# A change to a kernel

A Trainium2 kernel in raw Bass. Each change is traced through the code before it is run; then its result is given, and at the end why.

## The inputs

From the reference program:

~~~python
D_MODEL = 2048
BATCH = 1
SEQ = 256
DEPTH = 2
A_WIDTH = D_MODEL // 2
B_WIDTH = D_MODEL - A_WIDTH
A_GROUPS = 8
A_GROUP_DIM = A_WIDTH // A_GROUPS
CHUNK = 128
CONV_WIDTH = 3
ATTN_HEAD_DIM = 128
ATTN_HEADS = D_MODEL // ATTN_HEAD_DIM
DILATED_BRANCHES = ((128, 1), (512, 4), (2048, 16))
ATTN_BLOCK = 128
ROPE_THETA = 10000.0
FFN_DIM = 4 * D_MODEL
N_EVEN = (DEPTH + 1) // 2
N_ODD = DEPTH // 2
RMS_EPS = 1e-6
LN_EPS = 1e-5
ROPE_DIM = 64
Q_BLOCK = 128
NORM_EPS = 1e-6
NEG_INF = -1e30
DA_HEADS = 4
DA_QK_DIM = 64
DA_V_DIM = 128
DA_WIDTH = DA_HEADS * DA_V_DIM
DA_SUBLN_EPS = 1e-5
SW_HEADS = 16
SW_KV_HEADS = 2
SW_HEAD_DIM = 64
SW_WINDOW = 128
SW_WIDTH = SW_HEADS * SW_HEAD_DIM
SW_KV_WIDTH = SW_KV_HEADS * SW_HEAD_DIM
MLA_HEADS = 4
MLA_NOPE_DIM = 128
MLA_ROPE_DIM = 64
MLA_V_DIM = 128
MLA_Q_RANK = 512
MLA_KV_RANK = 512
MLA_WIDTH = MLA_HEADS * MLA_V_DIM
D_MIX = DA_WIDTH + SW_WIDTH + MLA_WIDTH
D_IN = 5952
_drawn_inputs = setup_inputs
def setup_inputs(seed=0):
    out = dict(first_inputs(seed))
    for name, value in second_inputs(seed + 1).items():
        if name != "x":
            out[name + "_2"] = value
    return out
def setup_inputs(seed=0):
    import zlib
    import numpy as np
    out = dict(_drawn_inputs(seed))
    spreads = {}
    factors = {'pre_norm_w_2': 3.189,
     'post_norm_w_2': 4.845,
     'diff_lambda_q1_2': 3.382,
     'diff_lambda_k1_2': 3.653,
     'diff_lambda_q2_2': 8.0,
     'diff_lambda_k2_2': 4.761,
     'diff_subln_w_2': 8.0,
     'sink_logits_2': 7.836,
     'mla_q_norm_w_2': 8.0,
     'mla_kv_norm_w_2': 8.0}
    for name, (base, spread) in spreads.items():
        noise = np.random.default_rng([zlib.crc32(name.encode()), seed]).standard_normal(out[name].shape)
        drawn = base * np.exp(spread * noise) if base else spread * noise
        out[name] = jnp.asarray(drawn.astype(out[name].dtype))
    for name, factor in factors.items():
        out[name] = (out[name] * factor).astype(out[name].dtype)
    return out
~~~

## The kernel

This version passes the check below. Parts that the changes do not touch are left out, as marked.

~~~python
import math
import numpy as np
import concourse.bass as bass
from concourse import mybir
from contextlib import ExitStack
F32 = mybir.dt.float32
F32R = mybir.dt.float32r
I32 = mybir.dt.int32
ACT = mybir.ActivationFunctionType
ALU = mybir.AluOpType
AXIS_X = mybir.AxisListType.X
P = 128
TOKENS = 256
TB = TOKENS // P
D = 2048
KB = D // P
UNITS = 16
LAYERS = 2
A_BLOCKS = 8
WIDE = 4 * P
# ... lines 21 to 33 left out
N_LATENT = 8
N_MLA = 2 * MLA_HEADS
N_LAYER2 = N_DA + N_KV + N_SW + N_LATENT + N_MLA + N_OUT
# ... lines 37 to 53 left out
NORM_EPS = 1e-6
# ... lines 55 to 58 left out
LATENT = 4
# ... lines 60 to 64 left out
KV_NORM = Q_NORM + LAYERS * LATENT
SUBLN = KV_NORM + LAYERS * LATENT
# ... lines 67 to 73 left out
def build(nc, stream, x_t, x_rows, columns, gains_post, lambdas, w_spatial, b_spatial, positions, tables, out):
    ctx = ExitStack()
    with ctx:
# ... lines 77 to 79 left out
        def sem(name):
            if name not in sems:
                sems[name] = ctx.enter_context(nc.semaphore(name))
            return sems[name]
# ... lines 84 to 89 left out
        xs = sb("xs", [P, KB, 2, TOKENS], F32R)
# ... lines 91 to 97 left out
        with nc.sbuf_tensor("latent", [P, 2 * LATENT, 2, TOKENS], F32R) as latent:
# ... lines 99 to 116 left out
        scaled = sb("scaled", [P, 2, TOKENS])
        source = sb("source", [P, 2, TOKENS])
        squares = sb("squares", [P, WIDE])
        step = sb("step", [P, 2, TOKENS])
        latent_sq = step
# ... lines 122 to 125 left out
        turned = sb("turned", [P, TOKENS])
# ... lines 127 to 174 left out
        product_done, summed = sem("product_done"), sem("summed")
        def column(i):
            return col[:, i:i + 1]
        def latent_gain(l, i):
            return column((Q_NORM if i < LATENT else KV_NORM - LATENT) + i + LATENT * l)
# ... lines 180 to 225 left out
        def _(pe):
# ... lines 227 to 233 left out
            def product(c, s, x, units=UNITS, hooks=None, bank=None, freed=None, order=None, flip=False, first=True,
                        last=True):
                order = order or list(range(units))
                first_of[0] = None if flip or not first else order[0]
                def high_pass():
                    pe.wait_ge(high_ready, c + 1)
                    for kt in order:
                        if hooks and kt in hooks:
                            hooks[kt]()
                        mm = high_unit(s, kt, x, bank, flip and kt == order[-1])
                    return mm
                def low_pass():
                    pe.wait_ge(low_ready, c + 1)
                    for kt in order:
                        mm = low_unit(s, kt, x, not flip and last and kt == order[-1], flip and kt == order[0], bank)
                    return mm
                pe.wait_ge(summed, at(c - 3) if freed is None else freed)
                if flip:
                    low_pass()
                    mm = high_pass()
                else:
                    high_pass()
                    mm = low_pass()
                mm.then_inc(product_done, 1)
# ... lines 258 to 339 left out
            def out_section(c0, m, split0, pairs, first_free, out0, order=NATURAL, hooks=None, last=True):
# ... lines 341 to 344 left out
                for g in range(GROUPS):
                    c, banks = c0 + 4 * g, pairs[g % 2]
                    if g < 2:
                        pe.wait_ge(summed, c0 if g else first_free)
# ... lines 349 to 365 left out
            def input_group(c, n, banks, out0):
# ... lines 367 to 377 left out
                one_half(c, 0, 0, xs, banks, ready=first(0))
                one_half(c + 1, 1, 0, xs, banks, ready=first(0), hooks={third: lambda: turn_rows(m, 2)})
                one_half(c, 0, 1, xs, banks, ready=first(1), hooks={fourth: lambda: turn_rows(m, 3)}, low_last=False)\
                    .then_inc(product_done, 1)
                one_half(c + 1, 1, 1, xs, banks, ready=first(1), low_last=False,
                         hooks={4: lambda: turn_rows(m, 4), 8: lambda: turn_rows(m, 5)}).then_inc(product_done, 1)
                parts_apart(c + 2, 2, xs, banks, second,
                            hooks={8: lambda: (turn_rows(m, 6), turn_rows(m, 7))})
                parts_apart(c + 3, 3, xs, banks, second)
            def column_sums(part, first, last):
                for n in range(TB):
                    mm = nc.tensor.matmul(extra[:, TOKENS + n:TOKENS + n + 1], part[:, n * P:(n + 1) * P],
                                          ones[:, 0:1], start=(first and n == 0), stop=last, skip_group_check=True)
                return mm
# ... lines 392 to 427 left out
            def mlp_section(c0, split0, n, r, m, off, out0):
# ... lines 429 to 435 left out
                for q in range(FFN_QUARTERS):
# ... lines 437 to 439 left out
                    for j in range(KT_WIDE if q == 0 else 0, KB):
                        s, hooks = j % 4, None
                        if q == 0 and j == KT_WIDE:
                            hooks = {12: lambda: spread(r)}
                        if q == 0 and j == KT_WIDE + 1:
                            hooks = {2: turn_up}
                        freed = None
                        if q == 0 and j < KT_WIDE + 2:
                            pe.wait_ge(sem("rows_out"), before + FINAL_GROUPS)
                            freed = c
                        if q and j < 4:
                            pe.wait_ge(sem("rows_out"), before + TB * (GROUPS - 1) + (TB if s > 1 else 0))
                            freed = c - KB
                        product(c + j, s, xs, bank=(s + off) % 4, freed=freed, hooks=hooks,
                                flip=s % 2 == 1 and (q > 0 or j > 7))
                    c = c + KB
                    out_section(c, m, split0 + KB * q, ((off, off + 1), (2 - off, 3 - off)), c - 2,
                                out0 + FINAL_GROUPS * q, last=q == FFN_QUARTERS - 1)
            for i, (a, b) in enumerate(FIRST_PIECES):
                last = b == KT_WIDE
                wide_high(0, 0, 0, xs, 0, units=range(a, b), high=None if last else (sem("first_high"), i + 1), xs_base=0)
                mm = wide_low(0, 0, 0, xs, 0, units=range(a, b), low=None if last else (sem("first_low"), i + 1))
            mm.then_inc(product_done, 1)
            for i in range(1, 4):
                wide_product(i, i, i, xs, 0, xs_base=0)
            wide_product(4, 0, 0, xs, 2)
# ... lines 466 to 474 stand in the diff
                pe.wait_ge(sem("av_staged"), j + 1)
                pe.wait_ge(sem("mix_read"), at(j))
                for n in range(TB):
                    mm = nc.tensor.matmul(head_out[:, n * P:(n + 1) * P], v_nat[:, n, :], spatial[:, j],
                                          start=True, stop=True, skip_group_check=True)
                mm.then_inc(sem("mix_done"), 1)
            def gating(j, first):
                c = A_BLOCKS + 4 * j
                if first:
                    pe.wait_ge(sem("av_copied"), TB)
                product(c, 0, xs)
                if first:
                    pe.wait_ge(sem("spatial_ready"), 1)
                product(c + 1, 1, xs, flip=True)
                if first:
                    pe.wait_ge(sem("av_copied"), 2 * TB)
                product(c + 2, 2, xs)
                product(c + 3, 3, xs, hooks={4: lambda: mix(j)}, flip=True)
            gating(0, True)
            for j in range(1, A_BLOCKS):
                gating(j, False)
            out_section(C_OUT0, 0, 0, ((0, 1), (2, 3)), C_OUT0 - 2, 0, MIX0_ORDER)
            mlp_section(C_MLP0, 16, 1, 1, 1, 2, FINAL_GROUPS)
# ... lines 498 to 503 left out
            for i in range(HEADS // 4):
# ... lines 505 to 509 left out
                else:
                    pe.wait_ge(summed, c - 2)
                    for j in range(4):
                        wide_product(c + j, j, j, xs, 2 - off)
# ... lines 514 to 520 left out
                for g in range(4):
# ... lines 522 to 524 left out
                    product(cq, s, xs, bank=(s + off) % 4)
# ... lines 526 to 529 left out
                    product(cq + 1, s + 1, xs, bank=(s + 1 + off) % 4, hooks={0: lambda: spread(2)} if hd == 0 else None)
# ... lines 531 to 537 left out
            for l in range(LAYERS):
                c0, u0, o0, v0, r0 = C_LAYER2 + N_LAYER2 * l, 16 + 28 * l, 16 + 16 * l, l, 4 + 7 * l
# ... lines 540 to 569 left out
                for hd in range(DA_HEADS):
                    for j in range(3):
# ... lines 572 to 576 left out
                        product(c, p % 4, xs, bank=query_banks.get(p, p % 4), freed=freed,
                                hooks={0: lambda: spread(r0)} if p == 1 else None)
# ... lines 579 to 587 left out
                product(c, 0, xs)
                product(c + 1, 1, xs)
                diff_turns(hd)
                diff_out(hd - 1)
                product(c + 2, 2, xs, units=UNITS // 2, last=False)
                diff_weigh(hd)
                product(c + 3, 3, xs[:, UNITS // 2:], units=UNITS // 2, bank=2, first=False)
                def window_turns(b):
                    for j in range(2):
                        turn_prob(u0 + 8 + 2 * b + j, j)
                def window_weigh(b):
                    for j in range(2):
                        a = j * (P // 2)
                        weigh(u0 + 8 + 2 * b + j, j, vw_nat, o0 + DA_HEADS + b, part=(a, a + P // 2))
                def window(i, first):
                    for g in range(2):
                        b, c = 2 * i + g, c0 + N_DA + N_KV + 4 * i + 2 * g
                        lone = first and g == 0
                        product(c, 2 * g, xs, hooks={10: lambda: turn_value(v0, o0 + DA_HEADS)} if lone else None)
                        product(c + 1, 2 * g + 1, xs, hooks={13: lambda: diff_out(DA_HEADS - 1)} if lone
                                else {14: lambda: window_turns(b - 1)})
                        if not lone:
                            window_weigh(b - 1)
                        def ready():
                            pe.wait_ge(sem("rotated"), rot0 + 11 + b)
                        for j in range(2):
                            a = j * (P // 2)
                            scores(u0 + 8 + 2 * b + j, j, [(q_t[a:a + P // 2, :], kw_t[a:a + P // 2, :])], ready)
                window(0, True)
# ... lines 617 to 628 stand in the diff
                    product(c + i, i % 4, xs, hooks=hooks.get(i))
                    if i == 1:
                        window_weigh(SW_BLOCKS - 1)
                    if i == LATENT:
                        latent_stat(0)
                def latent_products(c, s, where, base, freed, hook=None):
                    pe.wait_ge(high_ready, c + 1)
                    pe.wait_ge(*freed)
                    pe.wait_ge(sem("latent_ready"), 2 * LATENT * (l + 1))
                    for m in range(len(where)):
                        for kt in range(LATENT):
                            w = w_high[:, s, (LATENT * m + kt) * P:(LATENT * m + kt + 1) * P]
                            for part in range(2):
                                nc.tensor.matmul(where[m], w, latent[:, base[m] + kt, part, :],
                                                 start=(m % 2 == 0 and kt == 0 and part == 0), stop=False,
                                                 skip_group_check=True)
                    if hook:
                        hook()
                    pe.wait_ge(low_ready, c + 1)
                    for m in range(len(where)):
                        for kt in range(LATENT):
                            w = w_low[:, s, (LATENT * m + kt) * P:(LATENT * m + kt + 1) * P]
                            mm = nc.tensor.matmul(where[m], w, latent[:, base[m] + kt, 0, :], start=False,
                                                  stop=(kt == LATENT - 1), skip_group_check=True)
                    mm.then_inc(product_done, 1)
                def halves(*banks):
                    return [acc[b][:, a:a + TOKENS] for b in banks for a in (0, TOKENS)]
                def latent_values(c, s, banks, hook):
                    pe.wait_ge(high_ready, c + 1)
                    for a in range(LATENT):
                        for part in (0, 1):
                            for n in range(TB):
                                wide_unit(w_high, s, latent, LATENT + a, a, part, n, banks[n], a == 0 and part == 0, False)
                    hook()
                    pe.wait_ge(low_ready, c + 1)
                    for a in range(LATENT):
                        for n in range(TB):
                            mm = wide_unit(w_low, s, latent, LATENT + a, a, 0, n, banks[n], False, a == LATENT - 1)
                    mm.then_inc(product_done, 1)
                def mla_scores(first):
                    for hd in (first, first + 1):
                        def ready():
                            pe.wait_ge(sem("rotated"), rot0 + 19 + hd // 2)
                            pe.wait_ge(sem("nope_ready"), MLA_HEADS * l + hd + 1)
                        scores(u0 + 24 + hd, hd % 2, [(mla_q[hd % 2], mla_k[hd % 2]),
                                                      (mla_qr[hd // 2], kr_pair[:, hd % 2, :])], ready)
                def mla_turns(first):
                    for hd in (first, first + 1):
                        turn_prob(u0 + 24 + hd, hd % 2)
# ... lines 678 to 686 stand in the diff
                pe.wait_ge(sem("nope_ready"), MLA_HEADS * l + 2)
                product(c + 4, 0, xs, bank=2, freed=c + 2)
                mla_turns(0)
                latent_products(c + 5, 1, halves(0, 1), (0, LATENT, 0, LATENT),
                                (sem("v_four_ready"), TB * (HEADS // 4 + 2 * l + 2)), lambda: mla_weigh(0))
                product(c + 6, 2, xs, bank=3, freed=c + 2, hooks={4: lambda: mla_weigh(1), 15: lambda: mla_scores(2)})
                product(c + 7, 3, xs, bank=2, freed=c + 5)
                mla_turns(2)
                out_section(c + N_MLA, 4 + l, 160 + KB * l, ((0, 1), (2, 3)), c + N_MLA - 1, out0 + FINAL_GROUPS, hooks={
                    0: {4: lambda: mla_weigh(2)}, 1: {2: lambda: mla_weigh(3)}})
        @block.scalar
        def _(act):
            def high(c, s, units=UNITS):
                act.wait_ge(landed[s], (c - s) * 4 + 16)
                nc.scalar.activation(w_high[:, s, 0:units * P], raw[:, s, 0:units * P], ACT.Copy)\
                    .then_inc(high_ready, 1)
            def ahead(c, s, units=UNITS):
                high(c + AHEAD, (s + AHEAD) % 4, units)
            def post_square(m, g, n, src):
                act.wait_ge(sem("post_squared"), at(FINAL_GROUPS * m + TB * g + n))
                nc.scalar.activation(squares[:, :], src, ACT.Square, accum_out=post_sums[:, n, g:g + 1])\
                    .then_inc(sem("post_squared"), 1)
            def passage(m, c, last_sum, gain_read):
                def turn(k):
# ... lines 711 to 714 left out
                    for b in range(KT_WIDE):
                        kt = KT_WIDE * j + b
                        nc.scalar.activation(xs[:, kt, 0, rows(n)], turn_banks[k % 3][:, b * P:(b + 1) * P], ACT.Copy,
                                             scale=column(G_PRE + KB * (m + 1) + kt)).then_inc(sem("xs_high"), 1)
                def pre_square(k):
# ... lines 720 to 722 left out
                    nc.scalar.activation(squares[:, :], h[:, n, wide_cols(j)], ACT.Square,
# ... lines 724 to 769 left out
            def mlp_section(c0, src0, m, out0, after_first=None):
                for q in range(FFN_QUARTERS):
                    c = c0 + 2 * KB * q
                    if q == 0:
                        high(c + 5, 1)
                        act.wait_ge(summed, c + KT_WIDE)
# ... lines 776 to 807 left out
            def swap(rot, c, s, half, to=swapped, free=None):
                act.wait_ge(summed, c + 1)
# ... lines 810 to 833 left out
            nc.scalar.activation(squares[:, 0:TB], minus_half[:, :], ACT.Copy)
            act.wait_ge(sem("columns_landed"), 16)
            for i, (a, b) in enumerate(INPUT_PIECES):
                act.wait_ge(sem(f"x_landed_{i}"), 16)
                for kt in range(a, b):
                    nc.scalar.activation(xs[:, kt, 0, :], x_in[:, kt, :], ACT.Copy, scale=column(G_PRE + kt))\
# ... lines 840 to 933 left out
            for l in range(LAYERS):
                c0, u0, o0, v0 = C_LAYER2 + N_LAYER2 * l, 16 + 28 * l, 16 + 16 * l, l
                rot0, gate0, src0, done0, r0 = 32 + 20 * l, 16 * l, 144 + 16 * l, 16 + 24 * l, 4 + 7 * l
                def gate_tanh(g):
                    act.wait_ge(sem("gate_scaled"), gate0 + g + 1)
# ... lines 939 to 983 left out
                        b, c = 2 * i + g, c0 + N_DA + N_KV + 4 * i + 2 * g
                        lone = first and g == 0
                        ahead(c, 2 * g)
                        swap(rot0 + 10 + b, c, 2 * g, 32)
                        if not lone:
                            window_copies(b - 1)
                        ahead(c + 1, 2 * g + 1)
                        gate_tanh(DA_HEADS + b)
                        if lone:
                            split_high(src0 + DA_HEADS - 1, DA_HEADS - 1, 0)
                        for j in range(2):
                            exp_scores(u0 + 8 + 2 * b + j, j, sink=column(SINK + 16 * l + 8 * j + b))
                        if not lone:
                            split_high(src0 + DA_HEADS + b - 1, DA_HEADS + b - 1, 0)
                window(0, True)
                for i in range(1, SW_BLOCKS // 2):
                    window(i, False)
                c = c0 + N_DA + N_KV + N_SW
                for i in range(N_LATENT):
                    if i == 1:
                        window_copies(SW_BLOCKS - 1)
                    ahead(c + i, i % 4, 2 * LATENT if i == N_LATENT - 2 else UNITS)
                    act.wait_ge(sem("latent_scaled"), N_LATENT * l + i + 1)
# ... lines 1007 to 1016 stand in the diff
                        split_high(src0 + 11, 11, 0)
                c = c + N_LATENT
                ahead(c, 0)
                gate_tanh(12)
                for pair in range(2):
                    act.wait_ge(product_done, c + 2)
                    act.wait_ge(sem("rot_sin"), rot0 + 18 + pair)
                    if pair:
                        act.wait_ge(sem("qr_cos"), l + 1)
                    exchange(acc[1][:, pair * TOKENS:(pair + 1) * TOKENS], 32)
                ahead(c + 1, 1)
                ahead(c + 2, 2)
                ahead(c + 3, 3)
                exp_scores(u0 + 24, 0)
                exp_scores(u0 + 25, 1)
                copy_four(HEADS // 4 + 2 * l + 1, (0, 1), r0 + 6, c + 4, done0 + DA_HEADS)
                ahead(c + 4, 0)
                gate_tanh(13)
                copy_prob(u0 + 24, 0)
                copy_prob(u0 + 25, 1)
                ahead(c + 5, 1)
                split_high(src0 + 12, 12, 0)
                split_high(src0 + 13, 13, 0)
# ... lines 1040 to 1052 left out
        def _(pool):
# ... lines 1054 to 1062 left out
            pool.wait_ge(sem("spatial_landed"), 16)
            nc.gpsimd.affine_select(out=spatial[:, :, :], in_=spatial[:, :, :], compare_op=ALU.is_ge, fill=0.0, base=0,
                                    pattern=[[0, A_BLOCKS], [1, P]], channel_multiplier=-1)\
                .then_inc(sem("spatial_ready"), 1)
            pool.wait_ge(sem("av_var_ready"), 1)
            nc.gpsimd.tensor_tensor(av_root, av_var, minus_half[:, :], ALU.pow).then_inc(sem("av_root_ready"), 1)
            def post_roots(m):
                for n in range(TB):
                    pool.wait_ge(sem("post_mean_ready"), TB * m + n + 1)
                    nc.gpsimd.tensor_tensor(post_root[:, n:n + 1], post_mean[:, n:n + 1], minus_half[:, n:n + 1], ALU.pow)\
                        .then_inc(sem("post_root_ready"), 1)
            for m in range(3):
                post_roots(m)
                root(m + 1, "spread_done", m + 1)
            for l in range(LAYERS):
                post_roots(3 + l)
                root(4 + 7 * l, "spread_done", 4 + 3 * l)
                root(5 + 7 * l, "spread_done", 5 + 3 * l)
                for hd in range(1, DA_HEADS):
                    root(5 + 7 * l + hd, "out_read", 16 + 16 * l + hd)
                for k in range(2):
                    first = N_LATENT * l + LATENT * k
                    if l or k:
                        pool.wait_ge(sem("latent_counted"), 2 * l + k)
# ... lines 1087 to 1096 stand in the diff
                        root(9 + 7 * l, "out_read", 16 + 16 * l + DA_HEADS)
            post_roots(NORMS - 1)
        @block.vector
        def _(dve):
            V = nc.vector
            def low(c, s, units=UNITS):
                dve.wait_ge(high_ready, c + 1)
                V.tensor_tensor(w_low[:, s, 0:units * P], raw[:, s, 0:units * P], w_high[:, s, 0:units * P],
                                ALU.subtract).then_inc(low_ready, 1)
            def ahead(c, s, units=UNITS):
                low(c + AHEAD, (s + AHEAD) % 4, units)
            def sum_halves(c, s, bank=None, count=1):
                dve.wait_ge(product_done, c + 1)
                V.tensor_reduce(y[:, s % 2, :],
                                acc[s if bank is None else bank][:, :].rearrange("p (a t) -> p t a", a=2),
                                AXIS_X, ALU.add)\
                    .then_inc(summed, count)
            def scale_by(to, c, s, scale, done):
                dve.wait_ge(summed, c + 1)
                V.tensor_tensor(to, y[:, s % 2, :], scale, ALU.mult).then_inc(sem(done), 1)
            def mean(r, count, eps, stat_sem, value):
                dve.wait_ge(sem(stat_sem), value)
                dve.wait_ge(sem("root_ready"), at(r))
                V.tensor_scalar(mean_of, extra[:, TOKENS:TOKENS + TB], 1.0 / count, eps, ALU.mult, ALU.add)\
                    .then_inc(sem("mean_ready"), 1)
# ... lines 1122 to 1125 left out
            def post_mean_of(m, n):
# ... lines 1127 to 1129 left out
                V.scalar_tensor_tensor(out=post_mean[:, n:n + 1], in0=post_sums[:, n, GROUPS - 1:GROUPS], scalar=1.0 / D,
                                       in1=post_part[:, n:n + 1], op0=ALU.mult, op1=ALU.add)\
                    .then_inc(sem("post_mean_ready"), 1)
            def post_part_of(m):
                dve.wait_ge(sem("post_squared"), FINAL_GROUPS * m + TB * (GROUPS - 1))
                V.tensor_reduce(post_three, post_sums[:, :, 0:GROUPS - 1], AXIS_X, ALU.add)\
                    .then_inc(sem("post_three_ready"), 1)
                dve.wait_ge(sem("post_three_ready"), m + 1)
                V.tensor_scalar(post_part, post_three, 1.0 / D, NORM_EPS, ALU.mult, ALU.add)\
# ... lines 1139 to 1144 left out
            def add_rows(m, k, ready):
# ... lines 1146 to 1150 left out
                V.scalar_tensor_tensor(out=h[:, n, wide_cols(j)], in0=branch[:, n, wide_cols(j)],
                                       scalar=post_root[:, n:n + 1], in1=h[:, n, wide_cols(j)], op0=ALU.mult, op1=ALU.add)\
                    .then_inc(sem("h_ready"), 1)
            def passage(m, r, c, last_rows, ready, sum_rows=None):
                norm = m + 1
                def add(k):
                    add_rows(m, k, ready)
                def xs_low(k):
                    n, j = TURNS[k]
                    dve.wait_ge(sem("xs_high"), inputs_at(norm, k))
                    for b in range(KT_WIDE):
                        kt = KT_WIDE * j + b
                        V.scalar_tensor_tensor(out=xs[:, kt, 1, rows(n)], in0=turn_banks[k % 3][:, b * P:(b + 1) * P],
                                               scalar=column(G_PRE + KB * norm + kt), in1=xs[:, kt, 0, rows(n)],
# ... lines 1165 to 1169 left out
                add(0)
                add(1)
                if sum_rows:
# ... lines 1173 to 1177 left out
                    add(2)
                else:
# ... lines 1180 to 1182 left out
                    add(2)
                    low(c + 1, 1)
                add(3)
                xs_low(2)
                add(4)
                xs_low(3)
                add(5)
                low(c + 2, 2)
                xs_low(4)
                add(6)
                xs_low(5)
                add(7)
# ... lines 1195 to 1197 left out
                V.tensor_copy(unused, minus_half[:, :]).then_inc(summed, KB)
                dve.wait_ge(sem("pre_squared"), FINAL_GROUPS * (m + 1))
                V.tensor_reduce(pre_total, pre_sums, AXIS_X, ALU.add).then_inc(sem("pre_summed"), 1)
                dve.wait_ge(sem("pre_summed"), m + 1)
                dve.wait_ge(sem("root_ready"), r)
                V.tensor_scalar(mean_of, pre_total, 1.0 / D, NORM_EPS, ALU.mult, ALU.add).then_inc(sem("mean_ready"), 1)
# ... lines 1204 to 1227 left out
            def mlp_section(c0, split0, up0, m, r, off, out0, next_r):
                def rows_summed(q, g, n):
# ... lines 1230 to 1233 left out
                    else:
                        V.tensor_tensor(part, part, bank[:, :], ALU.add).then_inc(sem("rows_out"), 1)
# ... lines 1236 to 1243 left out
                for n in range(TB):
                    V.tensor_scalar(v_four[:, n, :], acc[2 - off + n][:, :], root_of[:, n:n + 1], 0.0, ALU.mult, ALU.max)\
                        .then_inc(*((summed, KT_WIDE) if n else (sem("source_ready"), KT_WIDE)))
                low(c0 + 5, 1)
                low(c0 + 6, 2)
                for q in range(FFN_QUARTERS):
# ... lines 1250 to 1270 left out
                    if q < FFN_QUARTERS - 1:
# ... lines 1272 to 1281 left out
                        V.tensor_copy(unused, minus_half[:, :]).then_inc(summed, KB)
# ... lines 1283 to 1308 left out
            def rotate_cos(c, s, table):
                dve.wait_ge(summed, c + 1)
                V.tensor_tensor(scaled[:, 0, :], y[:, s % 2, :], table[:, 0, :], ALU.mult).then_inc(sem("rot_cos"), 1)
            def rotate(rot, cos, table, to, free):
                dve.wait_ge(sem("swapped_ready"), rot + 1)
                V.tensor_tensor(turned[:, :], swapped[:, :], table[:, 1, :], ALU.mult).then_inc(sem("rot_sin"), 1)
# ... lines 1315 to 1317 left out
                V.tensor_tensor(to[:, :], scaled[:, 0, :], turned[:, :], ALU.add).then_inc(sem("rotated"), 1)
            def mask_max(u, bank, mask, scale, neg_sink=None):
                dve.wait_ge(sem("scores_done"), u + 1)
                dve.wait_ge(sem("prob_turned"), at(u - 1))
                V.scalar_tensor_tensor(out=prob[:, bank, :], in0=score[bank][:, 0:COLS], scalar=scale, in1=mask,
                                       op0=ALU.mult, op1=ALU.add).then_inc(sem("masked"), 1)
# ... lines 1324 to 1331 left out
            def normalise(u, bank, sink=None):
                dve.wait_ge(sem("exp_ready"), 2 * u + 2)
                if sink is not None:
                    dve.wait_ge(sem("sink_ready"), sink + 1)
                    V.tensor_tensor(denom(bank), denom(bank), exp_sink(bank), ALU.add).then_inc(sem("sink_added"), 1)
                    dve.wait_ge(sem("sink_added"), sink + 1)
                V.reciprocal(inverse(bank), denom(bank)).then_inc(sem("inverse_ready"), 1)
                dve.wait_ge(sem("inverse_ready"), u + 1)
                for t, (lo, hi) in enumerate(((0, P), (P, COLS))):
                    op = V.tensor_scalar(prob[:, bank, lo:hi], prob[:, bank, lo:hi], inverse(bank, t), None, ALU.mult)
                op.then_inc(sem("prob_ready"), 1)
            dve.wait_ge(sem("columns_landed"), 16)
            for i, (a, b) in enumerate(INPUT_PIECES):
                for kt in range(a, b):
                    dve.wait_ge(sem("xs_high"), kt + 1)
                    V.scalar_tensor_tensor(out=xs[:, kt, 1, :], in0=x_in[:, kt, :], scalar=column(G_PRE + kt),
                                           in1=xs[:, kt, 0, :], op0=ALU.mult, op1=ALU.subtract)\
                        .then_inc(sem("xs_ready"), 1)
                for p, (a, b) in enumerate(FIRST_PIECES[:2] if i == 0 else FIRST_PIECES[2:] if i == 1 else []):
                    last = b == KT_WIDE
                    dve.wait_ge(*((high_ready, 1) if last else (sem("first_high"), p + 1)))
                    V.tensor_tensor(w_low[:, 0, a * WIDE:b * WIDE], raw[:, 0, a * WIDE:b * WIDE],
                                    w_high[:, 0, a * WIDE:b * WIDE], ALU.subtract)\
                        .then_inc(low_ready if last else sem("first_low"), 1)
                if i > 1:
                    low(i - 1, i - 1)
            for part, to in enumerate((squares[:, 0:TOKENS], turned[:, :])):
                k = part * KB // 2
                dve.wait_ge(sem("squared"), k + KB // 2)
                V.tensor_reduce(to, x_squares[:, k:k + KB // 2, :].rearrange("p k t -> p t k"), AXIS_X, ALU.add)\
# ... lines 1362 to 1367 stand in the diff
            V.tensor_copy(unused, minus_half[:, :]).then_inc(summed, A_BLOCKS)
            ahead(4, 0)
            mean(0, D, NORM_EPS, "stat_done", 1)
            ahead(5, 1)
            scale_out(0, scale_pre[:, :])
            for j in range(6, A_BLOCKS):
                ahead(j, j % 4)
            def gating(j, first):
                c = A_BLOCKS + 4 * j
                sum_halves(c, 0)
                scale_by(v_t[:, :], c, 0, scale_pre[:, :], "gc_ready")
                ahead(c, 0)
                if first:
                    dve.wait_ge(sem("av_copied"), 2 * TB)
                    for n in range(TB):
                        for k in range(2):
                            V.bn_stats(bn[:, n, k, :], a_v[:, n, k * 512:(k + 1) * 512]).then_inc(sem("av_stats"), 1)
                    dve.wait_ge(sem("av_stats"), 4)
                    for n in range(TB):
                        V.bn_aggr(av_moments[:, 2 * n:2 * n + 2], bn[:, n, :, :]).then_inc(sem("av_moments"), 1)
                    dve.wait_ge(sem("av_moments"), 2)
                    V.tensor_scalar(av_var, av_moments[:, 1:4:2], LN_EPS, None, ALU.add).then_inc(sem("av_var_ready"), 1)
                    dve.wait_ge(sem("av_root_ready"), 1)
# ... lines 1391 to 1400 left out
                for tap in (1, 2):
                    dve.wait_ge(sem("tap"), 3 * j + tap)
                    V.scalar_tensor_tensor(out=q_t[:, :], in0=conv_in[:, tap:tap + TOKENS],
                                           scalar=column(CONV + A_BLOCKS * tap + j), in1=q_t[:, :],
                                           op0=ALU.mult, op1=ALU.add).then_inc(sem("tap"), 1)
# ... lines 1406 to 1422 left out
                for n in range(TB):
                    op = V.tensor_tensor(turned[:, n * P:(n + 1) * P], head_out[:, n * P:(n + 1) * P], bias_s[:, j],
                                         ALU.add)
# ... lines 1426 to 1428 left out
                V.tensor_tensor(source[:, 1, :], k_t[:, :], turned[:, :], ALU.mult).then_inc(sem("source_ready"), 1)
# ... lines 1430 to 1448 left out
            for i, (turn, shift) in enumerate(((0.25, math.pi / 2), (0.0, 0.0))):
                link(V.tensor_scalar(turned[:, :], kw_t[:, :], 1.0 / two_pi, turn, ALU.mult, ALU.add))
                link(V.tensor_scalar(turned[:, :], turned[:, :], round_to_int, None, ALU.add))
                link(V.tensor_scalar(turned[:, :], turned[:, :], round_to_int, None, ALU.subtract))
                link(V.scalar_tensor_tensor(out=rope2[:, i, :], in0=turned[:, :], scalar=-pi_high, in1=kw_t[:, :],
                                            op0=ALU.mult, op1=ALU.add))
                for part in (-pi_mid, -pi_low):
                    link(V.scalar_tensor_tensor(out=rope2[:, i, :], in0=turned[:, :], scalar=part, in1=rope2[:, i, :],
                                                op0=ALU.mult, op1=ALU.add))
                link(V.tensor_scalar(rope2[:, i, :], rope2[:, i, :], shift, limit, ALU.add, ALU.min))
# ... lines 1459 to 1464 left out
            V.tensor_reduce(lam_dot, tanh_g[:, :].rearrange("p (i f) -> p i f", f=64), AXIS_X, ALU.add)\
# ... lines 1466 to 1476 left out
            def no_sums(c):
                dve.wait_ge(summed, c)
                V.tensor_copy(unused, minus_half[:, :]).then_inc(summed, 4)
            def four_chunks(c, spread_of, tables, done, count, query_bank):
                V.tensor_copy(unused, minus_half[:, :]).then_inc(summed, 4)
# ... lines 1482 to 1544 left out
            link(V.tensor_tensor(lam, lam, col[:, LAM_INIT:LAM_INIT + LAYERS], ALU.add))
# ... lines 1546 to 1551 left out
            for l in range(LAYERS):
                c0, u0, o0, v0, r0 = C_LAYER2 + N_LAYER2 * l, 16 + 28 * l, 16 + 16 * l, l, 4 + 7 * l
# ... lines 1554 to 1560 left out
                def gate_out(g, to=gate[:, :], used=0):
                    dve.wait_ge(sem("tanh_ready"), gate0 + g + 1)
                    dve.wait_ge(sem("source_ready"), 144 + gate0 + g - used)
                    V.scalar_tensor_tensor(out=to, in0=tanh_g[:, :], scalar=1.0, in1=scaled[:, 1, :],
                                           op0=ALU.add, op1=ALU.mult).then_inc(sem("gate_ready"), 1)
# ... lines 1566 to 1593 left out
                def diff_mean(hd):
                    dve.wait_ge(sem("head_squared"), DA_HEADS * l + hd + 1)
                    dve.wait_ge(sem("root_ready"), r0 + 1 + hd)
                    V.tensor_scalar(mean_of, head_sums, 1.0 / P, SUBLN_EPS, ALU.mult, ALU.add)\
                        .then_inc(sem("mean_ready"), 1)
                def diff_scale(hd):
                    dve.wait_ge(sem("root_ready"), r0 + 2 + hd)
# ... lines 1601 to 1663 left out
                V.tensor_tensor(turned[:, :], swapped[:, :], rope_s[:, 1, :], ALU.mult).then_inc(sem("rot_sin"), 1)
                dve.wait_ge(sem("rot_sin"), rot0 + 10)
                dve.wait_ge(sem("rot_cos"), cos0 + 10)
                for i, half in enumerate((slice(0, P // 2), slice(P // 2, P))):
                    op = V.tensor_tensor(kr_pair[half, i, :], scaled[half, 0, :], turned[half, :], ALU.add)
# ... lines 1669 to 1699 left out
                for i in range(N_LATENT):
                    sum_halves(c + i, i % 4)
                    if i > 1:
                        dve.wait_ge(sem("latent_squared"), N_LATENT * l + i - 1)
# ... lines 1704 to 1708 left out
                    ahead(c + i, i % 4, 2 * LATENT if i == N_LATENT - 2 else UNITS)
                    dve.wait_ge(sem("latent_high"), N_LATENT * l + i + 1)
                    dve.wait_ge(sem("latent_scaled"), N_LATENT * l + i + 1)
# ... lines 1712 to 1716 left out
                    if i == LATENT:
                        mean(r0 + 5, LATENT * P, NORM_EPS, "latent_counted", 2 * l + 1)
                    if i == LATENT + 1:
# ... lines 1720 to 1729 left out
                def mla_ropes():
                    dve.wait_ge(sem("scores_done"), u0 + 24)
                    for pair in range(2):
                        dve.wait_ge(sem("swapped_ready"), rot0 + 19 + pair)
                        if pair:
                            dve.wait_ge(sem("rotated"), rot0 + 19)
                        V.tensor_tensor(turned[:, :], swapped[:, :], rope_q[:, 1, :], ALU.mult).then_inc(sem("rot_sin"), 1)
                        V.tensor_tensor(scaled[:, 0, :], acc[1][:, pair * TOKENS:(pair + 1) * TOKENS], rope_q[:, 0, :],
                                        ALU.mult).then_inc(summed if pair else sem("qr_cos"), 1)
                        dve.wait_ge(*((summed, c + 2) if pair else (sem("qr_cos"), l + 1)))
                        dve.wait_ge(sem("rot_sin"), rot0 + 19 + pair)
                        V.tensor_tensor(mla_qr[pair], scaled[:, 0, :], turned[:, :], ALU.add).then_inc(sem("rotated"), 1)
                def mla_nopes(k, first, banks):
                    dve.wait_ge(product_done, c + k + 1)
                    dve.wait_ge(sem("scores_done"), u0 + 24 + first)
                    for hd, bank in zip((first, first + 1), banks):
                        V.tensor_tensor(mla_q[hd % 2], acc[bank][:, 0:TOKENS], scale_lat[:, 0, :], ALU.mult)
                        V.tensor_tensor(mla_k[hd % 2], acc[bank][:, TOKENS:], scale_lat[:, 1, :], ALU.mult)\
                            .then_inc(sem("nope_ready"), 1)
                def mla_max(hd):
                    mask_max(u0 + 24 + hd, hd % 2, mask_causal, 192.0 ** -0.5)
                def mla_normalise(hd):
                    normalise(u0 + 24 + hd, hd % 2)
# ... lines 1753 to 1764 stand in the diff
                mla_max(0)
                mla_max(1)
                ahead(c + 3, 3)
                mla_normalise(0)
                mla_normalise(1)
                mla_gate_in(4, 1, 2, 3)
                ahead(c + 4, 0)
                mla_gate_out(1)
                mla_finish(0)
                mla_nopes(5, 2, (0, 1))
                mla_low(0)
                ahead(c + 5, 1)
                mla_finish(1)
                mla_low(1)
                mla_max(2)
                mla_max(3)
                ahead(c + 6, 2)
                mla_normalise(2)
                mla_normalise(3)
                mla_gate_in(6, 2, 3, 2)
                mla_gate_out(2)
                mla_gate_in(7, 3, 2)
                ahead(c + 7, 3)
# ... lines 1788 to 1794 left out
def weight_stream(w_in_ab, w_out_ab, w_qkv, w_o, w_up, w_down, w_in_2, w_uq_2, w_ukv_2, w_out_2):
# ... lines 1796 to 1800 left out
    def blocks(w, first, count=1, width=P):
# ... lines 1802 to 1810 left out
    for first in range(width, 2 * width, WIDE):
# ... lines 1812 to 1837 left out
    for layer in range(LAYERS):
# ... lines 1839 to 1852 left out
        blocks(w, 4352, LATENT)
        blocks(w, 4864, LATENT)
# ... lines 1855 to 1878 left out
def per_feature(sink_logits_2, gains_pre, conv_w, q_norm, kv_norm, subln):
# ... lines 1880 to 1883 left out
    col[:, Q_NORM:Q_NORM + LAYERS * LATENT] = q_norm.reshape(LAYERS * LATENT, P).T
    col[:, KV_NORM:KV_NORM + LAYERS * LATENT] = kv_norm.reshape(LAYERS * LATENT, P).T
# ... lines 1886 to 1939 left out
~~~

## The check

Each version is built for the chip and then run in the instruction-level simulator with its race detector on. The run must end, and the outputs must be finite and agree with the reference within bounds. A version can fail by a data race, a semaphore race, a deadlock, NaN or inf, wrong values, a read of memory that it has not written, or a refusal by the build. The simulator fills memory that was never written with NaN and refuses most reads of bytes that still belong to an earlier tile.

## Change 1, to the kernel above

~~~diff
--- before.py
+++ after.py
@@ -466,9 +466,8 @@
             wide_product(5, 1, 1, xs, 2)
             def stat_of_input():
                 pe.wait_ge(sem("tables_landed"), 16)
-                pe.wait_ge(sem("square_added"), KB)
-                column_sums(squares[:, 0:TOKENS], True, False)
-                column_sums(turned[:, :], False, True).then_inc(sem("stat_done"), 1)
+                pe.wait_ge(sem("square_added"), KB + 1)
+                column_sums(squares[:, 0:TOKENS], True, True).then_inc(sem("stat_done"), 1)
             wide_product(6, 2, 2, xs, 2, hooks={3: stat_of_input})
             wide_product(7, 3, 3, xs, 2, hooks={1: lambda: spread(0)})
             def mix(j):
@@ -617,12 +616,9 @@
                 for i in range(1, SW_BLOCKS // 2):
                     window(i, False)
                 def latent_stat(k):
-                    i = LATENT * k + LATENT - 1
-                    pe.wait_ge(sem("latent_added"), (2 * l + k + 1) * (LATENT - 2))
+                    pe.wait_ge(sem("latent_added"), (2 * l + k + 1) * (LATENT - 1))
                     pe.wait_ge(sem("scale_ready"), 5 + 3 * l + k)
-                    column_sums(squares[:, 0:TOKENS], True, False)
-                    pe.wait_ge(sem("latent_squared"), 2 * LATENT * l + i + 1)
-                    column_sums(latent_sq[:, i % 2], False, True).then_inc(sem("latent_counted"), 1)
+                    column_sums(squares[:, 0:TOKENS], True, True).then_inc(sem("latent_counted"), 1)
                 c = c0 + N_DA + N_KV + N_SW
                 for i in range(N_LATENT):
                     hooks = {1: {14: lambda: window_turns(SW_BLOCKS - 1)}, LATENT + 2: {4: lambda: spread(r0 + 5)}}
@@ -678,9 +674,10 @@
                 def mla_weigh(hd):
                     weigh(u0 + 24 + hd, hd % 2, v_four[:, :, hd * P:(hd + 1) * P], o0 + 12 + hd, four=HEADS // 4 + 2 * l + 1)
                 c = c + N_LATENT
-                product(c, 0, xs, hooks={12: lambda: latent_stat(1)})
+                product(c, 0, xs)
+                latent_stat(1)
+                latent_products(c + 1, 1, halves(1), (0, 0), (summed, c - 2))
                 spread(r0 + 6)
-                latent_products(c + 1, 1, halves(1), (0, 0), (summed, c - 2))
                 latent_products(c + 2, 2, halves(2, 3), (0, LATENT, 0, LATENT), (summed, c))
                 pe.wait_ge(summed, c + 2)
                 latent_values(c + 3, 3, (0, 1), lambda: mla_scores(0))
@@ -1007,10 +1004,9 @@
                     nc.scalar.activation(latent[:, i, 0, :], scaled[:, i % 2, :], ACT.Copy,
                                          scale=latent_gain(l, i)).then_inc(sem("latent_high"), 1)
                     if i % LATENT > 1:
-                        act.wait_ge(sem("latent_added"), (2 * l + i // LATENT) * (LATENT - 2) + 1)
+                        act.wait_ge(sem("latent_added"), (2 * l + i // LATENT) * (LATENT - 1) + i % LATENT - 1)
                     elif i or l:
-                        act.wait_ge(sem("latent_counted"), 2 * l + i // LATENT)
-                        act.wait_ge(sem("latent_added"), (2 * l + i // LATENT) * (LATENT - 2))
+                        act.wait_ge(sem("latent_added"), (2 * l + i // LATENT) * (LATENT - 1))
                     nc.scalar.activation(latent_sq[:, i % 2, :], scaled[:, i % 2, :], ACT.Square)\
                         .then_inc(sem("latent_squared"), 1)
                     if i == 1:
@@ -1087,10 +1083,11 @@
                     pool.wait_ge(sem("latent_squared"), first + 2)
                     nc.gpsimd.tensor_tensor(squares[:, 0:TOKENS], latent_sq[:, 0], latent_sq[:, 1], ALU.add)\
                         .then_inc(sem("latent_added"), 1)
-                    pool.wait_ge(sem("latent_squared"), first + 3)
-                    pool.wait_ge(sem("latent_added"), (2 * l + k) * (LATENT - 2) + 1)
-                    nc.gpsimd.tensor_tensor(squares[:, 0:TOKENS], squares[:, 0:TOKENS], latent_sq[:, 0], ALU.add)\
-                        .then_inc(sem("latent_added"), 1)
+                    for i in (2, 3):
+                        pool.wait_ge(sem("latent_squared"), first + i + 1)
+                        pool.wait_ge(sem("latent_added"), (2 * l + k) * (LATENT - 1) + i - 1)
+                        nc.gpsimd.tensor_tensor(squares[:, 0:TOKENS], squares[:, 0:TOKENS], latent_sq[:, i % 2], ALU.add)\
+                            .then_inc(sem("latent_added"), 1)
                     if k:
                         root(10 + 7 * l, "spread_done", 6 + 3 * l)
                     else:
@@ -1362,6 +1359,9 @@
                     .then_inc(sem("square_added"), KB // 2)
                 if part == 0:
                     ahead(1, 1)
+            dve.wait_ge(sem("square_added"), KB)
+            V.tensor_tensor(squares[:, 0:TOKENS], squares[:, 0:TOKENS], turned[:, :], ALU.add)\
+                .then_inc(sem("square_added"), 1)
             ahead(2, 2)
             ahead(3, 3)
             dve.wait_ge(sem("half_set"), 1)
@@ -1753,12 +1753,12 @@
                 def mla_low(hd):
                     split_low(split0 + 12 + hd, 12 + hd, 0)
                 c = c + N_LATENT
-                mean(r0 + 6, LATENT * P, NORM_EPS, "latent_counted", 2 * l + 2)
                 mla_gate_in(0, 0, 0)
                 ahead(c, 0)
+                mean(r0 + 6, LATENT * P, NORM_EPS, "latent_counted", 2 * l + 2)
                 mla_gate_out(0)
+                mla_ropes()
                 scale_out(6 + 3 * l, scale_lat[:, 1, :])
-                mla_ropes()
                 ahead(c + 1, 1)
                 mla_nopes(2, 0, (2, 3))
                 ahead(c + 2, 2)
~~~

### Trace

1. Hunks in order.
- PE `stat_of_input`: waits `square_added` >= KB + 1 = 17; one column sum of `squares` into `extra[:, 256:258]`.
- PE `latent_stat`: waits `latent_added` >= 3(2l+k+1); its `latent_squared` wait and the read of `latent_sq` are gone.
- PE after the latent chunks: `latent_stat(1)` follows `product(c, 0)`; `latent_products(c + 1, ...)` moves ahead of `spread(r0 + 6)`.
- ACT: thresholds before Square change and the `latent_counted` wait goes.
- Pool: three adds per group into `squares`, formerly two.
- DVE start: `squares += turned`, then `square_added` +1.
- DVE MLA: `mla_gate_in(0, 0, 0)` and `ahead(c, 0)` move before `mean(r0 + 6, ...)`; `mla_ropes()` moves before `scale_out(6 + 3 * l, ...)`.

2. Input statistic. The two reductions bring `square_added` to 8 and 16. DVE waits for 16, adds in place in SBUF, and reaches 17, so both operands have landed. PE waits for 17. The operands are SBUF tiles on VectorE, which is legal.

3. `column_sums(..., True, True)`: n=0 has start=True and clears the bits of the bank. n=1 has start=False on column 257, whose bit is then clear, so it overwrites, as the Trainium skill's PSUM page states. The one remaining pass gives the full sum because `squares` already holds both halves.

4. Pool counts, l=0. k=0: the first add waits `latent_squared` 2 and makes `latent_added` 1. i=2 waits 3 and `latent_added` 1, then makes 2. i=3 waits 4 and `latent_added` 2, then makes 3. k=1: `latent_counted` 1, then squares 6, 7, 8 give 4, 5, 6. For l=1 the bases are 6 and 9, ending at 12. PE waits for 3, 6, 9, 12: exact. The `latent_counted` wait also keeps Pool off `squares` until PE has read it.

5. ACT thresholds. i=2 waits 1: the add that read slot 0 is done. i=3 waits 2; slot 1 was read by the first add. i=4 and 5 wait 3: all of group 0 has been read. i=6 waits 4, i=7 waits 5. At l=1, i=0 waits 6. PE no longer reads `latent_sq`, so dropping `latent_counted` leaves no reader of those slots unguarded.

6. Could i=6 or i=7 block for ever? Add 4 stands behind Pool's `root(9 + 7 * l)`, which needs the mean that DVE takes at i=4. That needs `latent_stat(0)`, after `product(c + 4)`. Its 3 adds need squares 0 to 3. Add 5 needs square 6, which ACT issues before i=7. No cycle on the printed lines.

7. The MLA start, for a cycle: `product(c)` comes first, then `latent_stat(1)` on `latent_added` 6, then `latent_counted` 2, then DVE's mean, Pool's root, `spread(r0 + 6)` and `scale_out`. `mla_ropes` needs ACT's exchange after `product_done` c + 2, now issued before that spread. PE's `summed` c + 2 comes from the second rope pair. This order closes without a hang.

8. What did the old first `mean` order for DVE? It waited on `latent_counted` 2l+2, and PE raised that only after `pe.wait_ge(sem("latent_squared"), 2 * LATENT * l + i + 1)`, i.e. 8 for l=0. So when `mla_gate_in(0, 0, 0)` began, all eight ACT Squares had completed. Now `mla_gate_in` precedes any such wait.

9. What does the gate input write? `gate_out` reads `scaled[:, 1, :]` under `tanh_ready` and `source_ready`, so the gate input stage must put its value there. ACT's last latent pair reads the same bytes: at i=7, `latent[:, i, 0, :]` is made from `scaled[:, i % 2, :]`, then `latent_sq[:, 1, :]` is the Square of `scaled[:, 1, :]`.

10. Does another wait cover that Square? In its loop DVE waits `latent_squared` >= N_LATENT * l + i - 1, which at i=7 is 6: Squares 0 to 5. It waits `latent_high` 8, but that increment sits on the Copy, issued before the Square. The Square itself waits `latent_added` 5, which needs Pool to finish an add after Square 6, so it can stay pending well after `latent_high` 8.

11. Does `product(c, 0)` carry the order? It waits `high_ready` c + 1 and `low_ready` c + 1, both produced at i=5 with three-ahead conversion, and `summed` c - 3. None follows Square 7. The old hook at 12 inside that product is gone. So `product_done` c + 1 gives DVE leave to sum and scale while ACT may still be about to read `scaled[:, 1, :]`. The body of `mla_gate_in` is left out; a private `latent_squared` wait there is not visible, and the old order made it unnecessary.

12. `scaled[:, 0, :]`: `mla_ropes` writes it after the new place of `mean`, whose `latent_counted` 2l+2 follows `latent_added` 6 and so Square 8. Closed.

13. `scale_lat[:, 1, :]`: `scale_out` is now followed by `ahead(c + 1, 1)` and `mla_nopes(2, 0, (2, 3))`. Those waits are `high_ready`, `product_done` c + 3 and `scores_done` u0 + 24. None of their producers waits for the new `scale_ready`; PE's last such wait was 6 + 3l, the previous scale. Formerly `mla_ropes` stood between and waited on increments of later DVE instructions. The Trainium skill's VectorE page says its drain is no visibility fence for a same-engine read after write, though one intervening DVE op removed the measured staleness. The body of `scale_out` is left out, so a closing wait there cannot be excluded. This is a second, weaker exposure.

14. Weighing: counts, column sums and progress hold. The leading fault is the write of `scaled[:, 1, :]` by the first MLA gate against ACT's eighth Square, an order lost when `mean` moved behind the gate. It is met just before the `scale_lat` read. Both are unordered accesses with otherwise plausible values, so the forecast is a race report, with reservation for the unseen helper bodies.

Verdict before the run: it fails with a data race (chance of passing: 27 in 100).

### Result

The version failed with a data race.

~~~text
RaceCondition: Single-core race (core 0)
WRITE(scaled) without proper synchronization with prior op READ(scaled) which is Activation instruction #1138, but this WRITE is only synchronized with Activation instructions through #1137.
Prior Instruction I-20986 : ACT Activation wait:S[latent_added]>=5 out=[dt.float32@step_set+256:[[512, 128], [1, 256]]] in=[dt.float32@scaled_set+256:[[512, 128], [1, 256]], 0, 1, 0] func=ActivationFunctionType.Square  update:S[latent_squared]++1
Current Instruction I-26029 : DVE TensorTensor wait:S[summed]>=421 out=[dt.float32@scaled_set+256:[[512, 128], [1, 256]]] in=[dt.float32@y_set:[[512, 128], [1, 256]], dt.float32@scale_pre_set:[[256, 128], [1, 256]]] op=AluOpType.mult  update:S[gate_scaled]++1
~~~

## Trying a fix

Steps 8 to 11 found it. The prior operation I-20986, waiting `latent_added` >= 5, is layer 0's eighth Square, Activation #1138; I-26029, waiting `summed` >= 421, is the first MLA gate's multiply, ordered only through #1137. A `latent_squared` wait must precede it; step 13's `scale_lat` read also needs one.

~~~diff
--- before.py
+++ after.py
@@ -1754,4 +1754,5 @@
                     split_low(split0 + 12 + hd, 12 + hd, 0)
                 c = c + N_LATENT
+                dve.wait_ge(sem("latent_squared"), N_LATENT * (l + 1))
                 mla_gate_in(0, 0, 0)
                 ahead(c, 0)
@@ -1761,4 +1762,5 @@
                 scale_out(6 + 3 * l, scale_lat[:, 1, :])
                 ahead(c + 1, 1)
+                dve.wait_ge(low_ready, c + 2 + AHEAD)
                 mla_nopes(2, 0, (2, 3))
                 ahead(c + 2, 2)
~~~

`latent_squared` reaches 8 and 16 only after each layer's eighth Square, which needs no MLA gate, so no cycle is apparent. `low_ready` c + 2 + AHEAD comes from `ahead(c + 1, 1)`, a DVE instruction after `scale_out`, so it also covers that write and cannot block on the later `mla_nopes`. The remaining risk is another order lost through the moved `mean` or `mla_ropes`, in helper bodies that are left out. Chance of passing: 83 in 100.

The patched version passed the check.

The run confirms the `latent_squared` wait as the cure; the patched version was not run on a chip. That `scale_lat` "also needs one" rests on the unprinted `scale_out`: step 13 left it open, and no message reported it. The `low_ready` wait may add more order than needed. The new order of `mean` and `mla_ropes` stays.

## Why change 1 failed

The deciding rule is that a write must be ordered after another engine's earlier read of the same bytes. The Trainium skill's overview says engines run independently and unsynchronised access to the same memory is a real hazard. Before the change two waits carried that order. The first `mean` carried it through `latent_counted`. The hook `latent_stat(1)` inside `product(c, 0)` carried it through `product_done` c + 1, for which the gate waits. Dropping PE's own `latent_squared` wait loses nothing, since `latent_added` 6 follows the eighth Square. The order is lost because `mean` moved behind the gate and `latent_stat(1)` also moved behind the product; either of the two left in place would have kept it. A chip could square gate data and spoil the latent norm; not run.

The trace in hindsight. The forecast was right. Steps 8 to 11 decided it: the order that the old first `mean` carried, the Square's `latent_added` 5 wait, DVE's `latent_squared` 6 at i=7, and `latent_high` 8 sitting on the Copy all recount correctly and match the message. Step 14 goes too far when it says flatly that "Both are unordered accesses", although step 13 had left the second open and the check never reported it. It also lays the lost order on the move of `mean` alone, although the hook that step 11 notes as gone had carried the same order through `product_done` c + 1.

Step 9 inferred the gate's write to `scaled[:, 1, :]` from `gate_out`, and step 11 left open a private wait in the unprinted `mla_gate_in`. The message settles both: the write is there, and no private wait covers the Square.

Step 13 rested on the unprinted `scale_out`. The patched version puts a `low_ready` wait before `mla_nopes`, so its pass does not settle whether that read was exposed without one.

To carry over. When a wait is removed or moved behind other work on its engine, list every access that it ordered, also indirectly, then check each conflicting access now ahead of it for another path that keeps the order, such as a semaphore raised after the old wait on a third engine. A semaphore raised by one reader, here the Copy, does not cover a later reader of the same slot, here the Square.
